# A change to a kernel

A Trainium2 kernel in raw Bass for eight cores. Each change is traced through the code before it is run; then its result is given, and at the end why.

## The inputs

From the reference program:

~~~python
D_MODEL = 2048
BATCH = 1
SEQ = 512
DEPTH = 1
CHUNK = 64
Q_BLOCK = 128
HEAD_DIM = 128
N_HEADS = D_MODEL // HEAD_DIM
A_HEADS = N_HEADS // 4
A_SUB = HEAD_DIM // 2
B_HEADS = N_HEADS // 2
B_KV_HEADS = B_HEADS // 4
WINDOW = 128
W_CHUNKS = WINDOW // CHUNK
C_HEADS = N_HEADS - A_HEADS - B_HEADS
IDX_HEADS = 8
IDX_DIM = 64
TOPK_MAX = 256
NUM_BUCKETS = 32
MAX_DISTANCE = 128
D_FF = 5632
CONV_W = 3
EPS = 1e-6
A_Q = A_HEADS * 2 * A_SUB
A_V = A_HEADS * HEAD_DIM
B_Q = B_HEADS * HEAD_DIM
B_KV = B_KV_HEADS * HEAD_DIM
C_Q = C_HEADS * HEAD_DIM
C_KV = HEAD_DIM
C_IQ = IDX_HEADS * IDX_DIM
IN_SIZES = (A_Q, A_Q, A_V, B_Q, B_KV, B_KV, C_Q, C_KV, C_KV, C_IQ, IDX_DIM, IDX_HEADS)
SPLIT_POINTS = tuple(int(s) for s in np.cumsum(IN_SIZES)[:-1])
D_IN = int(sum(IN_SIZES))
kernel_name = 'hybrid_parallel_heads_chunk_causal_encoder'
_drawn_inputs = setup_inputs
def setup_inputs(seed: int = 0) -> dict:
    key = jax.random.key(seed)
    ks = jax.random.split(key, 24)
    def nrm(k, shape, s):
        return jax.random.normal(k, shape, jnp.float32) * s
    def gain(k, shape):
        return 1.0 + 0.05 * jax.random.normal(k, shape, jnp.float32)
    return {
        'x': nrm(ks[0], (BATCH, SEQ, D_MODEL), 1.0),
        'rel_bias': nrm(ks[1], (NUM_BUCKETS, N_HEADS), 0.3),
        'norm1_g': gain(ks[2], (DEPTH, D_MODEL)),
        'w_in': nrm(ks[3], (DEPTH, D_MODEL, D_IN), D_MODEL ** -0.5),
        'a_q_norm': gain(ks[4], (DEPTH, A_SUB)),
        'a_k_norm': gain(ks[5], (DEPTH, A_SUB)),
        'a_lambda_q1': nrm(ks[6], (DEPTH, A_SUB), 0.1),
        'a_lambda_k1': nrm(ks[7], (DEPTH, A_SUB), 0.1),
        'a_lambda_q2': nrm(ks[8], (DEPTH, A_SUB), 0.1),
        'a_lambda_k2': nrm(ks[9], (DEPTH, A_SUB), 0.1),
        'a_subln': gain(ks[10], (DEPTH, HEAD_DIM)),
        'b_q_norm': gain(ks[11], (DEPTH, HEAD_DIM)),
        'b_k_norm': gain(ks[12], (DEPTH, HEAD_DIM)),
        'b_sinks': nrm(ks[13], (DEPTH, B_HEADS), 0.5),
        'c_q_norm': gain(ks[14], (DEPTH, HEAD_DIM)),
        'c_k_norm': gain(ks[15], (DEPTH, HEAD_DIM)),
        'w_out': nrm(ks[16], (DEPTH, D_MODEL, D_MODEL), D_MODEL ** -0.5),
        'norm2_g': gain(ks[17], (DEPTH, D_MODEL)),
        'w_up': nrm(ks[18], (DEPTH, D_MODEL, 2 * D_FF), D_MODEL ** -0.5),
        'conv_w': nrm(ks[19], (DEPTH, CONV_W, D_FF), CONV_W ** -0.5),
        'conv_b': nrm(ks[20], (DEPTH, D_FF), 0.02),
        'w_down': nrm(ks[21], (DEPTH, D_FF, D_MODEL), D_FF ** -0.5),
    }
def setup_inputs(seed=0):
    import zlib
    import numpy as np
    out = dict(_drawn_inputs(seed))
    spreads = {}
    factors = {'a_q_norm': 2.92,
     'a_lambda_q1': 157.688,
     'a_lambda_k2': 135.146,
     'b_q_norm': 8.0,
     'b_k_norm': 8.0,
     'b_sinks': 8.0,
     'c_q_norm': 8.0,
     'c_k_norm': 8.0,
     'conv_b': 5.46,
     'a_subln': 3.111,
     'a_lambda_k1': 5.055}
    for name, (base, spread) in spreads.items():
        noise = np.random.default_rng([zlib.crc32(name.encode()), seed]).standard_normal(out[name].shape)
        drawn = base * np.exp(spread * noise) if base else spread * noise
        out[name] = __import__('jax').numpy.asarray(drawn.astype(out[name].dtype))
    for name, factor in factors.items():
        out[name] = (out[name] * factor).astype(out[name].dtype)
    return out
~~~

## The kernel

This version passes the check below. Parts that the changes do not touch are left out, as marked.

~~~python
import math
import numpy as np
import concourse.bass as bass
from concourse import mybir
F32 = mybir.dt.float32
F32R = mybir.dt.float32r
ALU = mybir.AluOpType
ACT = mybir.ActivationFunctionType
AX = mybir.AxisListType
CORES = 8
P = 128
SEQ, D = 512, 2048
CHUNK = 64
HD = 128
A_SUB = HD // 2
IDX_HEADS, IDX_DIM = 8, 64
TOPK = 128
BUCKETS = 32
D_FF = 5632
# ... lines 20 to 24 left out
OWN = SEQ // CORES
ROWS = OWN + CONV_W - 1
TT = SEQ // P
KT = D // P
BLK = 512
COLS = D // BLK
HEADS = D // HD
SUPER = D_FF // BLK
FT = D_FF // P
BIAS_SPAN = 640
B_KEYS = 256
B_SLOT = SEQ - B_KEYS
MAX_DISTANCE = 128
FAR = (SEQ - ROWS + 1 - MAX_DISTANCE) // 4 * 4
B_NEAR = SEQ - 3 * CHUNK
W_IN_BLOCKS = [
# ... lines 41 to 50 left out
BLOCK = {name: b for b, (name, _, _) in enumerate(W_IN_BLOCKS)}
NORMS = {"ckv": (1, 128), "ak": (8, 64), "bkv": (2, 128), "aq": (8, 64), "cq": (4, 128), "bq0": (4, 128), "bq1": (4, 128)}
G1, G2, PA_Q, PA_K, PB_Q, PB_K, PC_Q, PC_K, PA_SUB, N_PARAMS = 0, 16, 32, 33, 34, 35, 36, 37, 38, 39
# ... lines 54 to 58 left out
OUT_TILES = [(g[0] + 2 * j, c) for g in GROUPS[:2] for c in range(COLS) for j in range(2)]
OUT_COLS_AT = len(OUT_TILES)
OUT_TILES += [(g[0] + 2 * j, c) for c in range(COLS) for g in GROUPS[2:] for j in range(2)]
OUT_COL_TILES = (len(OUT_TILES) - OUT_COLS_AT) // COLS
PAIRS = KT // 2
IN_TILES = PAIRS * len(W_IN_BLOCKS)
CKV_FIRST = 2
IN_ORDER = [(BLOCK["ckv"], j) for j in range(CKV_FIRST)]
for j in range(PAIRS):
    IN_ORDER += [(BLOCK["iq"], j)] + [(BLOCK["ckv"], j + CKV_FIRST)] * (j + CKV_FIRST < PAIRS)
for name in ("ak", "av", "aq", "bkv", "cq", "bq0", "bq1"):
    IN_ORDER += [(BLOCK[name], j) for j in range(PAIRS)]
TILE_NO = {(W_IN_BLOCKS[b][0], j): i for i, (b, j) in enumerate(IN_ORDER)}
LAST_OF = {b: TILE_NO[name, PAIRS - 1] for name, b in BLOCK.items()}
# ... lines 73 to 78 stand in the diff
UP_AT = OUT_AT + len(OUT_TILES)
DOWN_AT = UP_AT + 2 * PAIRS * SUPER
DOWN_PAIRS = FT // 2
TILES = DOWN_AT + COLS * DOWN_PAIRS
OUT_PARTS = [(c, slice(c * BLK, (c + 1) * BLK)) for c in range(COLS - 1)]
OUT_PARTS += [(COLS - 1, slice(n, n + BLK // 2)) for n in (D - BLK, D - BLK // 2)]
HI_RING = 5
AHEAD = HI_RING - 1
SOFT_RING, PT_RING, OT_RING = 4, 2, 3
SQ_RING = 8
# ... lines 89 to 96 stand in the diff
    return sum(n for _, n in W_IN_BLOCKS[IN_ORDER[i][0]][1]) if i < IN_TILES else BLK
def parts_of(i):
    return 4 if i < IN_TILES and W_IN_BLOCKS[IN_ORDER[i][0]][2] else 2
def program_steps():
# ... lines 101 to 104 left out
    for part, at in enumerate((1.25, 3, 6.75, 10)):
# ... lines 106 to 109 left out
    for name, norm, root, scale, turn, apart in (("ckv", 16.25, 17, 17.75, 19, 0.25), ("ak", 24, 25, 26, 28, 0.25), ("bkv", 48, 49.5, 52.5, 56, 0.5)):
# ... lines 111 to 125 left out
    for h in range(IDX_HEADS):
        put(19.25 + 0.5 * h, ("index", h))
    for r in range(TOPK // 8):
# ... lines 129 to 135 stand in the diff
    slots = [50, 52, 54, 56, 57.75, 59, 60.25, 64, 65.5, 67, 68.5, 70, 71.25, 72.75, 74, 75.25, 76.5, 78.75, 79.75, 80.75, 81.75, 82.75,
             83.75, 84.75]
    in_slot = GROUPS[0] + [None] * 3 + GROUPS[1] + [None] * 2 + HEAD_ORDER[8:] + [None] * 3
    in_slot = [HEAD_ORDER.index(f) if f is not None else None for f in in_slot]
    for s, at in enumerate(slots):
# ... lines 141 to 154 left out
    for c in range(COLS):
        at = OUT_AT + OUT_COLS_AT + OUT_COL_TILES * (c + 1)
# ... lines 157 to 167 left out
    for s in range(SUPER):
        at = UP_AT + 2 * PAIRS * (s + 1)
# ... lines 170 to 174 left out
    for n, (c, _) in enumerate(OUT_PARTS):
        at = DOWN_AT + DOWN_PAIRS * (c + 1)
# ... lines 177 to 210 left out
def shared_uses(steps):
    uses, former, at = {}, {}, 0
    banks = [4, 5, 6]
    one = {"ss", "rstd1q", "iw", "kturn", "ikturn", "qturn", "index", "turn", "values", "mix", "oturn", "xturn", "hturn", "hsum", "dup", "gturn", "uturn", "dfold"}
    for s in steps:
# ... lines 216 to 218 left out
        for part in range(need):
            b = banks[at % len(banks)]
            uses.setdefault(s, []).append((b, former.get(b), at + 1))
# ... lines 222 to 228 stand in the diff
    assert uses[("ss",)][0][1] is None
    nth, seen = {}, {}
    for s in steps:
# ... lines 232 to 239 left out
    for b in EVAC_ORDER:
        tiles = W_IN_BLOCKS[b][2]
# ... lines 242 to 244 left out
    for _, _, tiles in W_IN_BLOCKS:
# ... lines 246 to 251 left out
    at = (nc.sbuf_base + 63) // 64 * 64
# ... lines 253 to 258 left out
    def tensor(name, shape, dt, offset):
        return nc.alloc_sbuf_tensor_at(name, [P, *shape], dt, offset=offset)
    TILE = 2 * BLK * 4
    acts_at = place(2 * KT * SEQ * 4)
    hi_at = place(HI_RING * TILE)
    KEYS_SIZE = 26624
    keys_at = place(KEYS_SIZE)
    EARLY_SIZE = (TT * BLK + 2 * SEQ) * 4
    early_at = place(EARLY_SIZE)
    rows_at = place((HEADS + PT_RING * 4) * ROWS * 4 + SEQ * 4)
    natq_at = place(BLK * 4)
    late_at = place(2 * OT_RING * 4 * ROWS * 4)
# ... lines 271 to 278 left out
    par = tensor("par", [N_PARAMS], F32, place(N_PARAMS * 4))
    kmask_at = place(SEQ * 4)
    kmask_ac = tensor("kmask_ac", [SEQ], F32, kmask_at)
# ... lines 282 to 287 left out
    sink_exp, inv_sum, sinks, neg_sinks = column("sink_exp", 8), column("inv_sum", 8), column("sinks", 8), column("neg_sinks", 8)
    ratio = column("ratio", 8)
    far_bias = column("far_bias", HEADS)
    lam_sum, lam_exp, neg_lam = column("lam_sum", 2), column("lam_exp", 2), column("neg_lam", 2)
    ss2, ss2_sum, rstd2, flag = column("ss2", 4), column("ss2_sum", 1), column("rstd2", 1), column("flag", 1)
    rstd2g, rstd2_dup, halo_ss = column("rstd2g", 1), column("rstd2_dup", 1), column("halo_ss", 1)
# ... lines 294 to 329 stand in the diff
    MIX = 2 * 4 * ROWS * 4
    mixed = [tensor(f"mixed{n}", [2, 4, ROWS], F32, a) for n, a in enumerate((late_at + KT * ROWS * 4, pT_at))]
    assert 2 * OT_RING * 4 * ROWS * 4 >= KT * ROWS * 4 + MIX and PT_RING * 4 * ROWS * 4 >= MIX
# ... lines 333 to 345 left out
    x_sq = tensor("x_sq", [SQ_RING, TT, P], F32, keys_at)
# ... lines 347 to 350 left out
    x2T = tensor("x2T", [KT, ROWS], F32, X2_AT)
# ... lines 352 to 359 left out
    xq_own = tensor("xq_own", [KT, ROWS], F32, late_at)
# ... lines 361 to 364 left out
    g_nat = tensor("g_nat", [BLK], F32, late_at)
    d_nat = tensor("d_nat", [2, BLK], F32, late_at)
    u_nat = tensor("u_nat", [BLK], F32, late_at + 2048)
# ... lines 368 to 385 stand in the diff
    bias_dram = nc.dram_tensor("bias_dram", (HEADS, BIAS_SPAN), F32, kind="Internal").ap()
    def sem(name):
        return nc.alloc_semaphore(name)
    x_in = [sem(f"x_in{j}") for j in range(PAIRS)]
    x_second_in, last_half_in = sem("x_second_in"), sem("last_half_in")
    raw_in = {a: sem(f"raw_in{n}") for n, a in enumerate(used)}
# ... lines 392 to 397 left out
    x_hi_ready, x_ready, x_squared, sq_summed, ss_rows_ready = (sem("x_hi_ready"), sem("x_ready"), sem("x_squared"), sem("sq_summed"),
# ... lines 399 to 402 left out
    hi_ready, lo_ready, pair_done, in_full, in_evac, shared_full = (sem("hi_ready"), sem("lo_ready"), sem("pair_done"), sem("in_full"),
# ... lines 404 to 412 left out
    xq_ready, pad_ready, own_copied, rows_evac = sem("xq_ready"), sem("pad_ready"), sem("own_copied"), sem("rows_evac")
# ... lines 414 to 435 left out
    def wide(ap):
        return ap.bitcast(F32)
# ... lines 438 to 448 left out
        return nat[:, step[2], 0:g * w], (g, w), k_ss[:, step[2] * g:(step[2] + 1) * g]
    def every_head(rows, heads, size):
# ... lines 451 to 457 stand in the diff
    LAST_K_NORM = ("knorm", BLOCK["bkv"], TT - 1)
    def squares_of(step):
        return squares_first if norm_no[step] <= norm_no[LAST_K_NORM] else squares_then
    norm_no = {s: n for n, s in enumerate(s for s in steps if s[0] in ("knorm", "qnorm", "onorm"))}
    def tiles_evacuated(b, n=None):
        tiles = W_IN_BLOCKS[b][2]
        return evacs_before[b] + (n + 1 if n is not None else len(tiles) if tiles else 1)
    block = nc.Block()
    block.__enter__()
# ... lines 467 to 496 stand in the diff
                sp.dma_start(sinks[:], sinks_in).then_inc(lam_loaded, 16)
# ... lines 498 to 505 stand in the diff
        sp.wait_ge(stored, 16 * len(OUT_PARTS))
    @block.gpsimd
    def _(pool):
        pool.dma_start(hot[0:BUCKETS, :], one_hot).then_inc(table_loaded, 16)
        pool.dma_start(table[0:BUCKETS, :], rel_bias).then_inc(table_loaded, 16)
# ... lines 511 to 533 left out
        def inverse_root(out_ap, sums, n, ready):
            rows, cols = sums.shape
            first = OWN if sums.shape[0] == HALO else 0
# ... lines 537 to 539 left out
            nc.gpsimd.tensor_tensor(out_ap, scratch, minus_half[first:first + rows, 0:cols], ALU.pow).then_inc(ready, 1)
# ... lines 541 to 544 left out
        for step in steps:
# ... lines 546 to 552 left out
            elif kind == "kroot":
                b = step[1]
                tiles = W_IN_BLOCKS[b][2]
                g, w = NORMS[W_IN_BLOCKS[b][0]]
                pool.wait_ge(squares_used, norm_no[("knorm", b, tiles[-1])] + 1)
# ... lines 558 to 567 left out
            elif kind == "bias_load":
                dst, f0, heads, s0, near, _, logits_done = bias_tables[step[1]]
                pool.wait_ge(bias_stored, 16)
# ... lines 571 to 577 stand in the diff
                pool.wait_ge(selected, 1)
                pool.wait_ge(masks_loaded, 48)
                linked(nc.gpsimd.tensor_tensor(selection[0:ROWS, :], selection[0:ROWS, :], kmask_ac[0:ROWS, :], ALU.add))
# ... lines 581 to 598 left out
            elif kind == "resid":
                pool.wait_ge(pair_done, SOFT_END)
                pool.dma_start(resid[0:OWN, :], xq[0:OWN, :]).then_inc(resid_loaded, 16)
                pool.wait_ge(q_turned, len(q_norms))
                for c in range(COLS):
                    pool.dma_start(x_halo[HALO * c:HALO * (c + 1), :], xq[OWN:, c * BLK:(c + 1) * BLK]).then_inc(halo_loaded, 16)
                pool.dma_start(conv_par[:], conv_in).then_inc(conv_loaded, 16)
# ... lines 606 to 611 left out
            elif kind == "pad":
                pool.wait_ge(pair_done, KEYS_END)
                nc.gpsimd.memset(oT_pad[:], 0.0).then_inc(pad_ready, 1)
    @block.scalar
    def _(act):
        def copy(dst, src, ready=None, scale=1.0):
            ins = nc.scalar.activation(dst, src, ACT.Copy, scale=scale)
            if ready is not None:
                ins.then_inc(ready, 1)
        for step in steps:
# ... lines 622 to 624 left out
            if kind == "xsplit":
                k = step[1]
                j = k // 2
# ... lines 628 to 640 stand in the diff
            elif kind == "ss":
                act.wait_ge(sq_summed, KT // COL_GROUPS)
                copy(ss_rows[:], bank[uses[("ss",)][0][0]][:], ss_rows_ready)
# ... lines 644 to 646 left out
            elif kind == "evac":
                b = step[1]
                name, _, tiles = W_IN_BLOCKS[b]
                last = LAST_OF[b] + 1
                if name in ROW_BLOCKS:
                    act.wait_ge(q_turned, q_norms.index(b))
                    act.wait_ge(pair_done, last)
                    copy(natq[0:OWN, :], bank[ROW_BLOCKS[name][0]][0:OWN, :], own_copied)
                    continue
                if tiles is None:
                    act.wait_ge(pair_done, last)
# ... lines 658 to 667 left out
                for m, t in enumerate(tiles):
                    if m < len(tiles) - 1:
                        act.wait_ge(in_full, full_before[b] + m + 1)
                    else:
                        act.wait_ge(pair_done, last)
# ... lines 673 to 686 left out
            elif kind in ("knorm", "qnorm", "onorm"):
# ... lines 688 to 690 left out
                else:
                    name, _, tiles = W_IN_BLOCKS[step[1]]
                    if name in ROW_BLOCKS:
                        act.wait_ge(rows_evac, list(ROW_BLOCKS).index(name) + 1)
                    else:
                        act.wait_ge(in_evac, tiles_evacuated(step[1], tiles.index(step[2]) if tiles else None))
# ... lines 697 to 779 left out
            elif kind == "gevac":
                s = step[1]
                act.wait_ge(pair_done, UP_AT + 2 * PAIRS * (s + 1))
# ... lines 783 to 796 left out
            elif kind == "gelu":
                act.wait_ge(conv_ready, n)
                nc.scalar.activation(gelu_g[:], conv[:], ACT.Gelu).then_inc(gelu_ready, 1)
            elif kind == "uevac":
                s = step[1]
                act.wait_ge(pair_done, UP_AT + 2 * PAIRS * s + PAIRS)
# ... lines 803 to 807 left out
            elif kind == "devac":
                c = step[1]
                act.wait_ge(pair_done, DOWN_AT + DOWN_PAIRS * (c + 1))
# ... lines 811 to 817 left out
    def _(dve):
# ... lines 819 to 826 left out
        for step in steps:
# ... lines 828 to 830 left out
            if kind == "xsplit":
                k = step[1]
                dve.wait_ge(x_hi_ready, k + 1)
# ... lines 834 to 840 stand in the diff
                dve.wait_ge(hi_ready, i + 1)
                slot, m = slot_of[i], width(i)
                v.tensor_tensor(w_lo[slot][:, :, 0:m], w_raw[slot][:, :, 0:m], wide(w_hi[:, i % HI_RING, :, 0:m]),
                                ALU.subtract).then_inc(lo_ready, 1)
# ... lines 845 to 851 stand in the diff
                edge = natq[OWN:ROWS, :]
                dve.wait_ge(q_turned, q_norms.index(step[1]))
                dve.wait_ge(pair_done, LAST_OF[step[1]] + 1)
                linked(v.tensor_copy(edge, halo[0:HALO, :]))
                dve.wait_ge(own_copied, list(ROW_BLOCKS).index(name) + 1)
                linked(v.tensor_tensor(natq[0:OWN, :], own[OWN:, :], natq[0:OWN, :], ALU.add))
                settle()
                for g in range(1, COL_GROUPS):
                    first = P // COL_GROUPS * g
# ... lines 861 to 869 left out
            elif kind == "lam":
                for col, scale in ((PA_Q, -A_SUB ** -0.5), (PB_Q, -HD ** -0.5), (PC_Q, -HD ** -0.5)):
                    v.tensor_scalar(par[:, col:col + 1], par[:, col:col + 1], scale, None, ALU.mult)
                v.tensor_scalar(par[:, PA_SUB:PA_SUB + 1], par[:, PA_SUB:PA_SUB + 1], 1.0 - LAM_INIT, None, ALU.mult).then_inc(par_ready, 1)
# ... lines 874 to 883 left out
            elif kind == "ss":
                dve.wait_ge(shared_full, shared_value)
                v.tensor_copy(ss_x[:], bank[shared][:, 0:TT]).then_inc(ss_taken, 1)
# ... lines 887 to 892 left out
            elif kind in ("knorm", "qnorm", "onorm"):
                src, (g, w), sums = norm_source(step)
                dve.wait_ge(squares_ready, norm_no[step] + 1)
                v.tensor_reduce(sums, squares_of(step)[0:src.shape[0], 0:g * w].rearrange("p (g w) -> p g w", g=g), AX.X,
                                ALU.add).then_inc(squares_used, 1)
            elif kind == "kscale":
                _, b, t = step
                g, w = NORMS[W_IN_BLOCKS[b][0]]
                dve.wait_ge(k_rstd_ready, k_norms.index(b) + 1)
# ... lines 902 to 909 left out
            elif kind == "iqturn":
                for part, (b, _, _) in enumerate(uses[step]):
                    dve.wait_ge(iq_hi_ready, part + 1)
                    lo = iq_stack[IDX_DIM:, 4 * part:4 * part + 4, :]
                    v.tensor_tensor(lo, heads4(b)[IDX_DIM:], wide(lo), ALU.subtract).then_inc(iq_ready, 1)
# ... lines 915 to 940 left out
            elif kind == "scores":
# ... lines 942 to 944 left out
                if grp == "b":
                    keys, biases, first = B_KEYS, bias_b[(f - 4) // 4][0:ROWS, f % 4, :], neg_sinks[0:ROWS, f - 4:f - 3]
# ... lines 947 to 994 left out
            elif kind == "ohalo":
# ... lines 996 to 998 left out
                for g in range(COL_GROUPS):
                    first = P // COL_GROUPS * g
# ... lines 1001 to 1014 left out
            elif kind == "xgain":
# ... lines 1016 to 1018 left out
                own = bank[x_bank][:, 0:4 * OWN].rearrange("p (j r) -> p j r", j=4)
                v.tensor_tensor(x2T[:, 4 * c:4 * c + 4, 0:OWN], own, over(par[:, G2 + 4 * c:G2 + 4 * c + 4], 4, OWN), ALU.mult).then_inc(x2_ready, 1)
            elif kind == "root2":
                dve.wait_ge(resid_squared, COLS)
                v.tensor_reduce(ss2_sum[0:OWN, :], ss2[0:OWN, :], AX.X, ALU.add).then_inc(ss2_summed, 1)
# ... lines 1024 to 1055 left out
            elif kind == "dfold":
                dve.wait_ge(shared_full, shared_value)
                cols = resid[0:OWN, OUT_PARTS[step[1]][1]]
                v.tensor_tensor(cols, bank[shared][0:OWN, 0:cols.shape[1]], cols, ALU.add).then_inc(out_ready, 1)
    @block.tensor
    def _(pe):
# ... lines 1062 to 1065 left out
        def three(o, l_hi, l_lo, r_hi, r_lo, start, stop):
            nc.tensor.matmul(o, l_hi, r_hi, start=start, stop=False)
            nc.tensor.matmul(o, l_hi, r_lo, start=False, stop=False)
            return nc.tensor.matmul(o, l_lo, r_hi, start=False, stop=stop)
        def loaded(i, part):
# ... lines 1071 to 1093 stand in the diff
            if part == 0:
                pe.wait_ge(lo_ready, i + 1)
                if first:
# ... lines 1097 to 1099 left out
            if part == 1:
                ins.then_inc(pair_done, 1)
        def mm(i, part):
            if i < IN_TILES:
                b, j = IN_ORDER[i]
                name, _, tiles = W_IN_BLOCKS[b]
                if name in ROW_BLOCKS:
                    if part == 0:
                        banks = ROW_BLOCKS[name]
                        if j == 0:
                            pe.wait_ge(xq_ready, 1)
# ... lines 1111 to 1113 left out
                        own_rows(i, banks[0], j == 0, j == PAIRS - 1, lambda k: xq_own[:, 2 * j + k, 0:OWN])
                        if j % 2:
                            halo_rows(i, banks[1], j == 1, j == PAIRS - 1, lambda n, k: xq_own[:, 2 * (j - 1 + n) + k, OWN:])
# ... lines 1117 to 1124 stand in the diff
                    pe.wait_ge(lo_ready, i + 1)
                if b == 0 and part % 2 == 0:
                    pe.wait_ge(x_ready, 2 * j + 2 if part or j == PAIRS - 1 else 2 * j + 1)
                last, m = j == PAIRS - 1, width(i)
                order = [(t, k) for t in tiles for k in range(2)] if last else [(t, k) for k in range(2) for t in tiles]
                for t, k in order[part * len(order) // 4:(part + 1) * len(order) // 4]:
# ... lines 1131 to 1137 stand in the diff
                if part == 3:
                    ins.then_inc(pair_done, 1)
            elif i < UP_AT:
# ... lines 1141 to 1156 left out
            elif i < DOWN_AT:
                s, n = divmod(i - UP_AT, 2 * PAIRS)
                half, j = divmod(n, PAIRS)
# ... lines 1160 to 1164 left out
                if half == 1:
                    b = GATE_BANKS[s % 2]
                    if part == 0:
                        loaded(i, 0)
# ... lines 1169 to 1175 stand in the diff
                elif part == 0:
                    b = UP_BANKS[s % 2]
                    if j == 0:
# ... lines 1179 to 1190 left out
        def transpose_rows(b, src, n, rows=ROWS):
# ... lines 1192 to 1195 left out
        for step in steps:
# ... lines 1197 to 1214 left out
            elif kind == "sumsq":
                part = step[1]
                pe.wait_ge(x_squared, COL_GROUPS * (part + 1))
# ... lines 1218 to 1228 left out
            elif kind == "rstd1q":
                pe.wait_ge(rstd1_ready, 1)
                nc.tensor.matmul(bank[shared][0:ROWS, 0:1], ident[:, P - ROWS:], rstd1[:, TT - 1:TT], start=True, stop=True).then_inc(shared_full, 1)
            elif kind == "iw":
                pe.wait_ge(in_evac, TT)
                nc.tensor.matmul(bank[shared][0:ROWS, 0:IDX_HEADS], reverse[:], nat[:, TT - 1, 256:256 + IDX_HEADS],
                                 start=True, stop=True).then_inc(shared_full, 1)
            elif kind == "kturn":
                _, b, j = step
                tiles = W_IN_BLOCKS[b][2]
# ... lines 1239 to 1250 left out
                pe.wait_ge(in_evac, tiles_evacuated(BLOCK["iq"]))
# ... lines 1252 to 1303 left out
            elif kind == "xturn":
                c = step[1]
                pe.wait_ge(resid_ready, c + 1)
                transpose_rows(shared, resid[:, c * BLK:(c + 1) * BLK], 4, OWN).then_inc(shared_full, 1)
# ... lines 1308 to 1325 left out
            elif kind == "dfold":
                pe.wait_ge(d_evac, n)
                c, cols = OUT_PARTS[step[1]]
                half = d_nat[:, c % 2, cols.start % BLK:(cols.stop - 1) % BLK + 1]
                nc.tensor.matmul(bank[shared][:, 0:half.shape[1]], fold[:], half, start=True, stop=True).then_inc(shared_full, 1)
    block.__exit__(None, None, None)
def masks(core):
    slot = np.arange(SEQ)[None, :]
    row = np.arange(ROWS)[:, None]
    first = OWN * (core + 1) - SEQ
# ... lines 1336 to 1341 left out
def bucket_one_hot():
    rel = np.arange(BIAS_SPAN) - (SEQ - 1)
    half, exact = BUCKETS // 2, BUCKETS // 4
# ... lines 1345 to 1349 left out
def kernel(**inputs):
# ... lines 1351 to 1354 left out
    def tiles(w):
        return w.reshape(-1, 2, P, w.shape[-1]).transpose(0, 2, 1, 3)
    def block_cols(b):
        return np.concatenate([a["w_in"][:, c:c + n] for c, n in W_IN_BLOCKS[b][1]], axis=1)
# ... lines 1359 to 1371 stand in the diff
        "lam": np.broadcast_to(np.stack([a[n] for n in ("a_lambda_q1", "a_lambda_k1", "a_lambda_q2", "a_lambda_k2")]), (P, 4, A_SUB)),
        "sinks": np.broadcast_to(a["b_sinks"], (P, len(a["b_sinks"]))),
        "far_bias": np.broadcast_to(a["rel_bias"][BUCKETS // 2 - 1], (P, HEADS)),
# ... lines 1375 to 1379 left out
    for core in range(CORES):
# ... lines 1381 to 1383 left out
        own = {
            "xT": keys.T.reshape(PAIRS, 2, P, TT, P).transpose(0, 2, 3, 1, 4),
            "xq": rows,
        }
# ... lines 1388 to 1394 stand in the diff
    trunk_kernel(nc, *args)
    r = run_bass_kernel_spmd(nc, [{f"in_{n}": m[n] for n in names} for m in in_maps], core_ids=list(range(CORES)))
    return np.concatenate([r.results[core]["out"][::-1] for core in range(CORES)]).reshape(1, SEQ, D)
~~~

## The check

Each version is built for the chip and then run in the instruction-level simulator with its race detector on. The run must end, and the outputs must be finite and agree with the reference within bounds. A version can fail by a data race, a semaphore race, a deadlock, NaN or inf, wrong values, a read of memory that it has not written, or a refusal by the build. The simulator fills memory that was never written with NaN and refuses most reads of bytes that still belong to an earlier tile.

## Change 1, to the kernel above

~~~diff
--- before.py
+++ after.py
@@ -73,6 +73,8 @@
 EVAC_ORDER = sorted(LAST_OF, key=LAST_OF.get)
 Q_BANK = {"iq": 7, "aq": 7}
 ROW_BLOCKS = {"cq": (0, 7), "bq0": (1, 2), "bq1": (7, 3)}
+WIDE_BLOCKS = [BLOCK[name] for name in ROW_BLOCKS]
+NARROW = [b for b in range(1, len(W_IN_BLOCKS)) if b not in WIDE_BLOCKS]
 OUT_BANKS, OUT_HALO = (0, 1, 7, 3), 2
 UP_BANKS, GATE_BANKS = (7, 2), (0, 1)
 OUT_AT = IN_TILES
@@ -89,8 +91,10 @@
 COL_GROUPS = 4
 B_HALF_END = TILE_NO["bkv", PAIRS // 2 - 1] + 1
 KEYS_END = LAST_OF[BLOCK["bkv"]] + 1
+WIDE_FROM = KEYS_END
 HALO = ROWS - OWN
 INDEX_END, XQ_BEGIN, A_END, C_END, C_SOFT_END, NAT_END, SOFT_END = 32, 45, 62, 70, 73, 57, 86
+SPARE_END = 70
 def group_of(f):
     return "a" if f < 4 else "b" if f < 12 else "c"
 def width(i):
@@ -129,7 +133,7 @@
         put(23 + 0.5 * r, ("topk", r))
     put(31.5, ("hide",))
     for n, load, parts in ((0, B_HALF_END, (46, 47)), (1, B_HALF_END, (48, 49)), (2, 52.5, (57, 58)), (3, 56.75, (62, 63)),
-                           (4, 66, (71,)), (5, 69.25, (75,))):
+                           (4, 66, (71,)), (5, SPARE_END + 0.25, (75,))):
         put(load, ("bias_load", n))
         for part, at in enumerate(parts):
             put(at, ("bias_mask", n, part))
@@ -222,7 +226,7 @@
             former[b] = (s, part)
             at += 1
     return uses
-def trunk_kernel(nc, xT, xq, w_ckv, w_in, w_out, w_up, w_down, par_in, conv_in, lam_in, sinks_in, far_in, rel_bias, one_hot,
+def trunk_kernel(nc, xT, xq, w_ckv, w_in, w_q, w_out, w_up, w_down, par_in, conv_in, lam_in, sinks_in, far_in, rel_bias, one_hot,
                  mask_ac, row_flag, out):
     steps = program_steps()
     uses = shared_uses(steps)
@@ -294,36 +298,38 @@
     ring = (nc.sbuf_usable_end - at) // TILE
     raw_at = place(ring * TILE)
     QUARTER, LO_AT = KT * P * 4, KT * SEQ * 4
-    acts_hi = tensor("acts_hi", [TT, KT, P], F32R, acts_at)
-    acts_lo = tensor("acts_lo", [TT, KT, P], F32R, acts_at + LO_AT)
-    x_raw = tensor("x_raw", [TT, KT, P], F32, acts_at + LO_AT)
-    halves = [acts_at + q * QUARTER for q in (2, 6)]
+    HALF_K = KT // 2
+    acts_hi = tensor("acts_hi", [2, TT, HALF_K, P], F32R, acts_at)
+    acts_lo = tensor("acts_lo", [2, TT, HALF_K, P], F32R, acts_at + LO_AT)
+    x_raw = tensor("x_raw", [2, TT, HALF_K, P], F32, acts_at + LO_AT)
+    def all_quarters(acts, k, n=1):
+        half, first = divmod(k, HALF_K)
+        return acts[:, half, :, first, :] if n == 1 else acts[:, half, :, first:first + n, :]
+    def quarter(acts, t, k):
+        return acts[:, k // HALF_K, t, k % HALF_K, :]
+    def both_halves(first, then, half):
+        return [acts_at + n * LO_AT + half * LO_AT // 2 + q * QUARTER // 2 for n in range(2) for q in range(first, then)]
+    halves = both_halves(2, 3, 0)
     bias = [tensor(f"bias{n}", [2, SEQ], F32, a) for n, a in enumerate(halves)]
-    bias_b = [tensor(f"bias_b{n}", [4, B_KEYS], F32, a) for n, a in enumerate(halves)]
+    bias_b = [tensor(f"bias_b{n}", [4, B_KEYS], F32, a) for n, a in enumerate((halves[0], raw_at))]
     soft = [tensor(f"soft{n}", [SOFT_RING // 2, SEQ], F32, a + QUARTER // 2) for n, a in enumerate(halves)]
     soft_b = tensor("soft_b", [SOFT_RING, B_KEYS], F32, halves[0] + QUARTER // 2)
     def slots(start, end):
         return [start + n * TILE for n in range((end - start) // TILE)]
     X2_AT = early_at + 4096 - KT * ROWS * 4
     assert X2_AT >= keys_at + 24576 and early_at == keys_at + KEYS_SIZE
-    def half_done(name, quarter_list, half):
-        places = [acts_at + q * QUARTER + half * QUARTER // 2 for q in quarter_list]
-        return TILE_NO[name, PAIRS // 2 * (half + 1) - 1] + 1, [a for p in places for a in slots(p, p + QUARTER // 2)]
-    more_slots = {}
-    for name, quarter_list in (("av", (0, 1, 4, 5)),):
-        for half in range(2):
-            done, places = half_done(name, quarter_list, half)
-            more_slots[done] = more_slots.get(done, []) + places
-    for done, places in ((INDEX_END, slots(early_at + 8192, early_at + EARLY_SIZE)), (A_END, slots(keys_at, keys_at + 16384)),
-                         (NAT_END, slots(early_at + 4096, early_at + 8192)), (C_END, slots(keys_at + 16384, keys_at + 20480)), (C_SOFT_END, slots(halves[1] + QUARTER // 2, halves[1] + QUARTER)),
-                         (SOFT_END, slots(keys_at + 20480, keys_at + 24576) + slots(halves[0], halves[0] + QUARTER) + slots(halves[1], halves[1] + QUARTER // 2)),
-                         (KEYS_END, slots(hi_at + TILE, hi_at + HI_RING * TILE)),
-                         (KEYS_END + 1, [a for q in (3, 7) for a in slots(acts_at + q * QUARTER, acts_at + (q + 1) * QUARTER)]),
-                         (UP_AT, slots(hi_at, hi_at + TILE))):
-        more_slots[done] = more_slots.get(done, []) + places
-    last_use = {a: UP_AT + 16 * 4 * n + 16 for n, a in enumerate(slots(keys_at, keys_at + FT * OWN * 4 + TILE - 1))}
-    early_slots = slots(late_at, late_at + 2 * OT_RING * 4 * ROWS * 4)
-    last_use |= {a: XQ_BEGIN for a in early_slots}
+    late_slot = slots(late_at, late_at + 2 * OT_RING * 4 * ROWS * 4)
+    ring_slots = slots(raw_at, raw_at + ring * TILE)
+    half_ends = [TILE_NO["av", PAIRS // 2 * (half + 1) - 1] + 1 for half in range(2)]
+    gated_from = {keys_at + n * TILE: UP_AT + 16 * 4 * n + 16 for n in range(3)}
+    SPARE = ring_slots[0]
+    wide_places = [(half_ends[half], a, TILES) for half in range(2) for a in both_halves(0, 1, half)]
+    wide_places += [(KEYS_END, hi_at + n * TILE, TILES) for n in (1, 3)]
+    wide_places += [(KEYS_END + 1, a, TILES) for a in both_halves(2, 3, 1)]
+    wide_places += [(A_END, a, min(gated_from.get(b, TILES) for b in (a, a + TILE))) for a in (keys_at, keys_at + 2 * TILE)]
+    wide_places += [(C_SOFT_END, halves[1], TILES), (SOFT_END, halves[0], TILES)]
+    single_places = [(INDEX_END, early_at + 2 * TILE, TILES), (NAT_END, early_at + TILE, TILES), (C_END, keys_at + 4 * TILE, TILES),
+                     (SOFT_END, keys_at + 5 * TILE, TILES), (SOFT_END, SPARE, TILES), (UP_AT, hi_at, TILES)]
     qT = tensor("qT", [HEADS, ROWS], F32, rows_at)
     pT_at = rows_at + HEADS * ROWS * 4
     pT = tensor("pT", [PT_RING, 4, ROWS], F32, pT_at)
@@ -368,18 +374,43 @@
     gelu_g = tensor("gelu_g", [4, OWN], F32, late_at + 4096)
     conv = tensor("conv", [4, OWN], F32, late_at + 4096 + 4 * OWN * 4)
     w_hi = tensor("w_hi", [HI_RING, 2, BLK], F32R, hi_at)
-    free = [(a, 0) for a in early_slots + slots(raw_at, raw_at + ring * TILE)]
-    slot_of, use_of, wait_of, used = [], [], [], {}
-    for i in range(TILES):
-        address, done = free[i]
+    free = [(a, 0) for a in late_slot + ring_slots]
+    slot_of, use_of, wait_of, landing_of, used = [], [], [], [], {}
+    def take(i, address, done, landing):
         slot_of.append(address)
         wait_of.append(done)
-        used[address] = used.get(address, 0) + 1
-        use_of.append(used[address])
-        for more in [address] + more_slots.get(i + 1, []):
-            if len(free) <= last_use.get(more, TILES):
-                free.append((more, i + 1))
+        landing_of.append(landing)
+        used[address] = used.get(address, 0) + (landing == address)
+        use_of.append(used[landing])
+    for i in range(WIDE_FROM):
+        address, done = free[i]
+        take(i, address, done, address)
+        if address not in late_slot or len(free) <= XQ_BEGIN:
+            free.append((address, i + 1))
+    left = {a: done for a, done in free[WIDE_FROM:] if a in ring_slots}
+    wide_places += [(max(left[a], left[a + TILE]), a, TILES) for a in ring_slots[1::2]]
+    single_places.append((left[SPARE], SPARE, SPARE_END))
+    for i in range(WIDE_FROM, TILES, 2):
+        double = min(p for p in wide_places if i + 2 <= p[2])
+        singles = sorted(p for p in single_places if i + 2 <= p[2])[:2]
+        if len(singles) == 2 and singles[1][0] < double[0]:
+            for n, (done, address, end) in enumerate(singles):
+                take(i + n, address, done, address)
+                single_places.remove((done, address, end))
+                single_places.append((i + 2, address, end))
+        else:
+            done, address, end = double
+            apart = i + 2 == TILES
+            for n in range(2):
+                take(i + n, address + n * TILE, done, address + n * TILE * apart)
+            wide_places.remove(double)
+            wide_places.append((i + 2, address, end))
     w_raw = {a: tensor(f"w_raw{n}", [2, BLK], F32, a) for n, a in enumerate(used)}
+    w_two = {a: tensor(f"w_two{n}", [4, BLK], F32, a) for n, a in enumerate(sorted({p[1] for p in wide_places}))}
+    def tile_of(i):
+        first = 2 * (slot_of[i] != landing_of[i])
+        wide = i >= WIDE_FROM and landing_of[i] in landing_of[i - 1:i] + landing_of[i + 1:i + 2]
+        return w_two[landing_of[i]][:, first:first + 2, :] if wide else w_raw[slot_of[i]][:]
     split_slots = list(dict.fromkeys(slot_of[:KEYS_END]))
     w_lo = {a: tensor(f"w_lo{n}", [2, BLK], F32R, a) for n, a in enumerate(split_slots)}
     bank = [nc.alloc_psum_tensor(f"bank{b}", [P, BLK], F32) for b in range(8)]
@@ -451,7 +482,7 @@
         return rows.rearrange("p (a s) -> p a s", a=1).to_broadcast([ROWS, heads, size])
     bias_tables = [(bias[n][0:ROWS], 2 * n, 2, 0, FAR, kmask_ac, 0) for n in range(2)]
     bias_tables += [(bias[n][0:ROWS], 12 + 2 * n, 2, 0, FAR, selection, 4 * (n + 1)) for n in range(2)]
-    bias_tables += [(bias_b[n][0:ROWS], 4 + 4 * n, 4, B_SLOT, B_NEAR, kmask_ac, 8 + 2 * (n + 1)) for n in range(2)]
+    bias_tables += [(bias_b[n][0:ROWS], 4 + 4 * n, 4, B_SLOT, B_NEAR, kmask_ac, 10 * (n == 0)) for n in range(2)]
     B_FIRST = soft_no[8]
     def soft_rows(a):
         return soft_b[:, a % SOFT_RING, :] if a >= B_FIRST else soft[a % SOFT_RING // 2][:, a % 2, :]
@@ -467,30 +498,37 @@
     @block.sync
     def _(sp):
         def load_tile(i):
+            b, j = IN_ORDER[i]
             if wait_of[i]:
                 sp.wait_ge(pair_done, wait_of[i])
-            if i < IN_TILES:
-                b, j = IN_ORDER[i]
-                src = w_in[(b - 1) * PAIRS + j] if b else w_ckv[j]
+            sp.dma_start(w_raw[slot_of[i]][:, :, 0:width(i)], w_in[NARROW.index(b) * PAIRS + j] if b else w_ckv[j]).then_inc(raw_in[landing_of[i]], 16)
+        def load_two(i):
+            sp.wait_ge(pair_done, max(wait_of[i:i + 2]))
+            if i < OUT_AT:
+                src = w_q[(i - WIDE_FROM) // 2]
             elif i < UP_AT:
-                src = w_out[i - OUT_AT]
+                src = w_out[(i - OUT_AT) // 2]
             elif i < DOWN_AT:
-                src = w_up[i - UP_AT]
+                src = w_up[(i - UP_AT) // 2]
             else:
-                src = w_down[i - DOWN_AT]
-            if i < TILES - 1:
-                sp.dma_start(w_raw[slot_of[i]][:, :, 0:width(i)], src).then_inc(raw_in[slot_of[i]], 16)
+                src = w_down[(i - DOWN_AT) // 2]
+            if landing_of[i] == landing_of[i + 1]:
+                sp.dma_start(w_two[slot_of[i]][:], src).then_inc(raw_in[landing_of[i]], 16)
+                return
+            sp.dma_start(w_raw[slot_of[i]][:], src[:, 0:2, :]).then_inc(raw_in[landing_of[i]], 16)
+            if i + 2 < TILES:
+                sp.dma_start(w_raw[slot_of[i + 1]][:], src[:, 2:4, :]).then_inc(raw_in[landing_of[i + 1]], 16)
             else:
                 for k in range(2):
-                    sp.dma_start(w_raw[slot_of[i]][:, k, :], src[:, k, :]).then_inc(last_half_in if k else raw_in[slot_of[i]], 16)
-        sp.dma_start(x_raw[:, :, 0, :], xT[0, :, :, 0, :]).then_inc(x_in[0], 16)
+                    sp.dma_start(w_raw[slot_of[i + 1]][:, k, :], src[:, 2 + k, :]).then_inc(last_half_in if k else raw_in[landing_of[i + 1]], 16)
+        sp.dma_start(all_quarters(x_raw, 0), xT[0, :, :, 0, :]).then_inc(x_in[0], 16)
         sp.dma_start(par[:], par_in).then_inc(par_loaded, 16)
         load_tile(0)
-        sp.dma_start(x_raw[:, :, 1, :], xT[0, :, :, 1, :]).then_inc(x_second_in, 16)
+        sp.dma_start(all_quarters(x_raw, 1), xT[0, :, :, 1, :]).then_inc(x_second_in, 16)
         for i in range(1, TILE_NO["iq", PAIRS - 1] + 1):
             b, j = IN_ORDER[i]
             if b == BLOCK["ckv"]:
-                sp.dma_start(x_raw[:, :, 2 * j:2 * j + 2, :], xT[j]).then_inc(x_in[j], 16)
+                sp.dma_start(all_quarters(x_raw, 2 * j, 2), xT[j]).then_inc(x_in[j], 16)
             load_tile(i)
             if i == TILE_NO["iq", 0]:
                 sp.dma_start(lam_rows[:], lam_in).then_inc(lam_loaded, 16)
@@ -498,8 +536,10 @@
         sp.dma_start(kmask_ac[0:ROWS, :], mask_ac).then_inc(masks_loaded, 16)
         sp.dma_start(flag[0:ROWS, :], row_flag).then_inc(masks_loaded, 16)
         sp.dma_start(far_bias[:], far_in).then_inc(masks_loaded, 16)
-        for i in range(TILE_NO["iq", PAIRS - 1] + 1, TILES):
+        for i in range(TILE_NO["iq", PAIRS - 1] + 1, WIDE_FROM):
             load_tile(i)
+        for i in range(WIDE_FROM, TILES, 2):
+            load_two(i)
         for n, (_, cols) in enumerate(OUT_PARTS):
             sp.wait_ge(out_ready, n + 1)
             sp.dma_start(out[:, cols], resid[0:OWN, cols]).then_inc(stored, 16)
@@ -571,7 +611,7 @@
                 if logits_done:
                     pool.wait_ge(logits_ready, logits_done)
                 else:
-                    pool.wait_ge(pair_done, B_HALF_END)
+                    pool.wait_ge(pair_done, SPARE_END if step[1] == 5 else B_HALF_END)
                 src = bass.AP(tensor=bias_dram.tensor, offset=f0 * BIAS_SPAN + near, ap=[[1, ROWS], [BIAS_SPAN, heads], [1, SEQ - near]])
                 pool.dma_start(dst[:, :, near - s0:], src).then_inc(bias_loaded[step[1]], 16)
             elif kind == "hide":
@@ -628,13 +668,13 @@
                 act.wait_ge(x_second_in if k == 1 else x_in[j], 16)
                 if k == 0:
                     act.wait_ge(par_loaded, 16)
-                copy(acts_hi[:, :, k, :], x_raw[:, :, k, :], x_hi_ready, par[:, G1 + k:G1 + k + 1])
+                copy(all_quarters(acts_hi, k), all_quarters(x_raw, k), x_hi_ready, par[:, G1 + k:G1 + k + 1])
                 if k >= SQ_RING:
                     act.wait_ge(sq_summed, (k - SQ_RING) // COL_GROUPS + 1)
-                nc.scalar.activation(x_sq[:, k % SQ_RING], x_raw[:, :, k, :], ACT.Square).then_inc(x_squared, 1)
+                nc.scalar.activation(x_sq[:, k % SQ_RING], all_quarters(x_raw, k), ACT.Square).then_inc(x_squared, 1)
             elif kind == "split":
                 i = step[1]
-                act.wait_ge(raw_in[slot_of[i]], 16 * use_of[i])
+                act.wait_ge(raw_in[landing_of[i]], 16 * use_of[i])
                 if i >= HI_RING:
                     act.wait_ge(pair_done, i - HI_RING + 1)
                 copy(w_hi[:, i % HI_RING, :, 0:width(i)], w_raw[slot_of[i]][:, :, 0:width(i)], hi_ready)
@@ -834,7 +874,7 @@
                 dve.wait_ge(x_squared, k + 1)
                 if k == 0:
                     dve.wait_ge(par_loaded, 16)
-                v.scalar_tensor_tensor(acts_lo[:, :, k, :], x_raw[:, :, k, :], par[:, G1 + k:G1 + k + 1], wide(acts_hi[:, :, k, :]),
+                v.scalar_tensor_tensor(all_quarters(acts_lo, k), all_quarters(x_raw, k), par[:, G1 + k:G1 + k + 1], wide(all_quarters(acts_hi, k)),
                                        ALU.mult, ALU.subtract).then_inc(x_ready, 1)
             elif kind == "split":
                 i = step[1]
@@ -845,7 +885,7 @@
             elif kind == "xq":
                 dve.wait_ge(pair_done, XQ_BEGIN + 1)
                 own = slice(P - ROWS, P)
-                v.tensor_tensor(xq_own[:], wide(acts_hi[:, TT - 1, :, own]), wide(acts_lo[:, TT - 1, :, own]), ALU.add).then_inc(xq_ready, 1)
+                v.tensor_tensor(xq_own.rearrange("p (h k) r -> p h k r", h=2), wide(acts_hi[:, :, TT - 1, :, own]), wide(acts_lo[:, :, TT - 1, :, own]), ALU.add).then_inc(xq_ready, 1)
             elif kind == "evac" and W_IN_BLOCKS[step[1]][0] in ROW_BLOCKS:
                 name = W_IN_BLOCKS[step[1]][0]
                 own, halo = (bank[b] for b in ROW_BLOCKS[name])
@@ -1071,23 +1111,23 @@
             if part and i == TILES - 1:
                 pe.wait_ge(last_half_in, 16)
             elif part == 0:
-                pe.wait_ge(raw_in[slot_of[i]], 16 * use_of[i])
+                pe.wait_ge(raw_in[landing_of[i]], 16 * use_of[i])
         def two_halves(i, b, lhs, first, last):
             for k in range(2):
                 loaded(i, k)
-                ins = nc.tensor.matmul(bank[b][OWN * k:OWN * (k + 1), :], lhs(k), w_raw[slot_of[i]][:, k, :], start=first, stop=last)
+                ins = nc.tensor.matmul(bank[b][OWN * k:OWN * (k + 1), :], lhs(k), tile_of(i)[:, k, :], start=first, stop=last)
             ins.then_inc(pair_done, 1)
         def own_rows(i, b, first, last, own_of):
             loaded(i, 0)
             for k in range(2):
-                ins = nc.tensor.matmul(bank[b][OWN * k:OWN * (k + 1), :], own_of(k), w_raw[slot_of[i]][:, k, :], start=first, stop=last)
+                ins = nc.tensor.matmul(bank[b][OWN * k:OWN * (k + 1), :], own_of(k), tile_of(i)[:, k, :], start=first, stop=last)
             return ins
         def halo_rows(i, b, first, last, halo_of):
             for n in range(2):
                 for k in range(2):
                     stationary = halo_of(n, k)
                     at = P // COL_GROUPS * (2 * n + k)
-                    ins = nc.tensor.matmul(bank[b][at:at + stationary.shape[-1], :], stationary, w_raw[slot_of[i - 1 + n]][:, k, :], start=first, stop=last)
+                    ins = nc.tensor.matmul(bank[b][at:at + stationary.shape[-1], :], stationary, tile_of(i - 1 + n)[:, k, :], start=first, stop=last)
                 ins.then_inc(pair_done, 1)
         def rows_pair(i, part, product, b, first, last, emptied_by):
             k = part
@@ -1117,8 +1157,8 @@
                     return
                 if tiles is None:
                     def product(k, hi, lo, start, stop):
-                        return three(bank[Q_BANK[name]][0:ROWS, :], acts_hi[:, TT - 1, 2 * j + k, P - ROWS:],
-                                     acts_lo[:, TT - 1, 2 * j + k, P - ROWS:], hi, lo, start, stop)
+                        return three(bank[Q_BANK[name]][0:ROWS, :], quarter(acts_hi, TT - 1, 2 * j + k)[:, P - ROWS:],
+                                     quarter(acts_lo, TT - 1, 2 * j + k)[:, P - ROWS:], hi, lo, start, stop)
                     rows_pair(i, part, product, Q_BANK[name], j == 0, j == PAIRS - 1, (in_evac, tiles_evacuated(b)))
                     return
                 if part == 0:
@@ -1131,7 +1171,7 @@
                     if j == 0 and k == 0:
                         fresh(t)
                         acc_emptied[t] = (in_evac, tiles_evacuated(b, tiles.index(t)))
-                    ins = three(bank[t][:, 0:m], acts_hi[:, t, 2 * j + k, :], acts_lo[:, t, 2 * j + k, :], w_hi[:, i % HI_RING, k, 0:m],
+                    ins = three(bank[t][:, 0:m], quarter(acts_hi, t, 2 * j + k), quarter(acts_lo, t, 2 * j + k), w_hi[:, i % HI_RING, k, 0:m],
                                 w_lo[slot_of[i]][:, k, 0:m], j == 0 and k == 0, last and k == 1)
                     if last and k == 1 and t != tiles[-1]:
                         ins.then_inc(in_full, 1)
@@ -1169,7 +1209,7 @@
                         if j == 0:
                             fresh(b)
                             acc_emptied[b] = (g_evac, s + 1)
-                    ins = nc.tensor.matmul(bank[b][0:ROWS, :], x2T[:, 2 * j + part, :], w_raw[slot_of[i]][:, part, :],
+                    ins = nc.tensor.matmul(bank[b][0:ROWS, :], x2T[:, 2 * j + part, :], tile_of(i)[:, part, :],
                                            start=j == 0 and part == 0, stop=j == PAIRS - 1 and part == 1)
                     if part == 1:
                         ins.then_inc(pair_done, 1)
@@ -1359,13 +1399,16 @@
     w_out = np.stack([tiles(a["w_out"][f * HD:(f + 2) * HD, c * BLK:(c + 1) * BLK])[0] for f, c in OUT_TILES])
     w_up = tiles(a["w_up"]).reshape(PAIRS, P, 2, 2, SUPER, BLK)[:, :, :, ::-1].transpose(4, 3, 0, 1, 2, 5).reshape(-1, P, 2, BLK)
     w_down = tiles(a["w_down"]).reshape(DOWN_PAIRS, P, 2, COLS, BLK).transpose(3, 0, 1, 2, 4).reshape(-1, P, 2, BLK)
+    def two_by_two(w):
+        return w.reshape(-1, 2, P, 2, BLK).transpose(0, 2, 1, 3, 4).reshape(-1, P, 4, BLK)
     def gain(name):
         v = a[name]
         return (np.concatenate([v, v]) if len(v) < P else v).reshape(-1, P).T
     shared = {
         "w_ckv": tiles(block_cols(0)),
-        "w_in": np.concatenate([tiles(block_cols(b)) for b in range(1, len(W_IN_BLOCKS))]),
-        "w_out": w_out, "w_up": w_up, "w_down": w_down,
+        "w_in": np.concatenate([tiles(block_cols(b)) for b in NARROW]),
+        "w_q": two_by_two(np.concatenate([tiles(block_cols(b)) for b in WIDE_BLOCKS])),
+        "w_out": two_by_two(w_out), "w_up": two_by_two(w_up), "w_down": two_by_two(w_down),
         "par": np.concatenate([gain(n) for n in ("norm1_g", "norm2_g", "a_q_norm", "a_k_norm", "b_q_norm", "b_k_norm", "c_q_norm",
                                                  "c_k_norm", "a_subln")], axis=1),
         "conv": np.concatenate([a["conv_w"], a["conv_b"][None]]).reshape(4, FT, P).transpose(2, 1, 0),
@@ -1388,7 +1431,7 @@
         own["mask_ac"], own["row_flag"] = masks(core)
         in_maps.append(shared | {n: np.ascontiguousarray(v) for n, v in own.items()})
     nc = bacc.Bacc("TRN2", target_bir_lowering=False, num_devices=CORES, dynamic_dma_scratch_size=4096)
-    names = ["xT", "xq", "w_ckv", "w_in", "w_out", "w_up", "w_down", "par", "conv", "lam", "sinks", "far_bias", "rel_bias", "one_hot",
+    names = ["xT", "xq", "w_ckv", "w_in", "w_q", "w_out", "w_up", "w_down", "par", "conv", "lam", "sinks", "far_bias", "rel_bias", "one_hot",
              "mask_ac", "row_flag"]
     args = [nc.dram_tensor(f"in_{n}", in_maps[0][n].shape, F32, kind="ExternalInput").ap() for n in names]
     args.append(nc.dram_tensor("out", (OWN, D), F32, kind="ExternalOutput").ap())
~~~

### Trace

1. The diff in order.
 - New lists WIDE_BLOCKS and NARROW; WIDE_FROM = KEYS_END; SPARE_END = 70. Bias table 5 loads at step 70.25.
 - New input `w_q`. `acts_hi`, `acts_lo` and `x_raw` become [2, TT, 8, P], with accessors. `halves`, `bias`, `soft` and `bias_b` move, with `bias_b[1]` going to `raw_at`.
 - The slot lists become `wide_places` and `single_places`. A new allocator adds `take`, `landing_of`, `w_two` and `tile_of`.
 - `bias_tables` and the Pool wait change. SP gets `load_two`.
 - ACT, DVE and PE operands are rewritten. The host packs weights two by two.

2. Numbers. The nine input blocks give IN_TILES = 72: ckv/iq 0–15, ak 16–23, av 24–31, aq 32–39, bkv 40–47, cq 48–55, bq0 56–63, bq1 64–71. So WIDE_FROM = 48, OUT_AT = 72, UP_AT = 72+32 = 104, DOWN_AT = 104+176 = 280, TILES = 368. Every boundary is even, so a pair (i, i+1) never straddles two weight tensors.

3. Activation layout. The half stride is 4·8·128·4 = 16384, the t stride 4096, and LO_AT 32768. `all_quarters(x_raw, 2j, 2)` is [P,4,2,128] and matches `xT[j]` [P,TT,2,P]; 2j and 2j+1 share a half because 8 is even. `quarter(acts, 3, k)[:, P-ROWS:]` is [P,66], as before. For `xq` the sources are [P,2,8,66] and the output `xq_own` is split (h k) with h=2, so k = 8h+k' agrees. In-place `acts_lo` over `x_raw` still uses the same bytes for each k.

4. Do `bias` and `soft` land on live activations? `halves` = acts_at+8192 and acts_at+40960, each 8192 bytes: t=2 then t=3, both for k 0–7. `bias` takes t=2. Its load waits `pair_done` ≥ 44, which is bkv j=3 complete; av and aq ended earlier. `soft` takes t=3, which the `xq` add reads after `pair_done` 46. The first scores step stands at 50, and its product comes from PE after tile 48, where PE executes `pe.wait_ge(xq_ready, 1)`. The add has therefore finished before the first soft row is written.

5. The rest of the activations. `both_halves(0, 1, half)` covers t=0,1 at 28 (av j=3 done) and at 32. `both_halves(2, 3, 1)` covers t=2,3 for k 8–15 at 49; count 49 comes from a cq matmul behind the `xq_ready` wait. These and `halves` tile the 65536 bytes without overlap.

6. `halves[1]` now returns as one 8192-byte slot at C_SOFT_END = 73, whereas `bias[1]` was held to 86 before. Is `bias[1]` finished? Its last contents are table 3, heads 14 and 15, and the old code reused those bytes after logits 12. `soft[1]` last holds row 11, the twelfth logits, and was already free at 73. Row 11 is made by adding `bias[1]`, so freeing row 11 comes later than the last read of `bias[1]`. The b heads use `bias_b[0]` and `raw_at`.

7. `bias_b[1]`, 4·256·4 = 4096 bytes, sits at SPARE = `ring_slots[0]`. The allocator offers SPARE only while i+2 ≤ 70, so tiles up to 69. Table 5 has `logits_done` 0, so Pool takes the else branch and waits `pair_done` ≥ 70. Its mask runs at 75, before the eighteenth scores slot at 78.75. SPARE returns at 86, the same bound the old b-table bytes had. Pool at 70.25 needs only tiles 0–69, so no cycle appears.

8. Allocator, first phase. `free` starts with late plus R ring slots. Each trip appends one, except late once `len(free)` > 45. `free[i]` always exists, late serves no tile above 45, and `free[48:]` holds each ring address once. A ring pair waits on the larger of its two counts.
 `ring_slots[1::2]` with `left[a + TILE]` needs R odd; some placements are left out, so R cannot be formed.

9. Second phase. At i=48 the smallest double is 28 (av, half 0), giving slots a and a+4096 with landing a. `used[a]` becomes 1, `used[a+TILE]` stays 0 but has its key, and both `use_of` are 1. One DMA adds 16 to `raw_in[a]`, and both tiles wait for 16. Doubles at 28, 28, 32 and 32 and the ring, hi and t=2,3 pairs come before reuse, so counts waited on trail the tile index. No load waits for its own tile. Can both SPARE entries be picked together? Before 70, SPARE's first entry and early+8192 sort before 86; from i=70 the first is filtered out.

10. Mixed use of a semaphore. A ring address a had its own loads in phase one, so `used[a]` carries on from that count. Its next DMA waits until both old tiles are consumed, and PE's waits stand behind the ACT waits through `hi_ready` and `lo_ready`. Two increments in flight on one `raw_in` are excluded, which the Trainium skill's DMA page demands, since a partial count does not identify the data.

11. The last pair, i=366. If double, `apart` is true and landings are a and a+TILE, each incremented. `load_two` issues src[:, 0:2] once, then two halves, the second on `last_half_in`. `loaded(367, 1)` waits on that semaphore. `tile_of` finds no equal neighbour and uses `w_raw`, the same bytes.

12. `tile_of` in the middle. The first tile of a double finds its landing in i+1 and takes planes 0:2; the second finds it in i-1 and takes 2:4. `halo_rows` calls `tile_of(i - 1 + n)` and works whatever the parity. `w_two` keys are built after the loop, but each removed address is re-added.

13. Gated bytes. `keys_at` as a double ends at min(120, 184) = 120, so its last tile is 119 at the latest; the first gated write follows `pair_done` 120. keys_at+8192 ends at 248. Hi slots 1–4 at 48 follow the last split tile, 47. The remaining singles keep their old gates: 32, 57, 70, 86, 104.

14. Host packing. `reshape(-1,2,P,2,BLK).transpose(0,2,1,3,4)` gives plane 2·tile+k, matching `tile_of`. `w_q` holds cq, bq0, bq1, the order of tiles 48–71, each 512 wide. `w_in` is indexed by `NARROW.index(b)` and stacked in that order. `names` and the signature insert `w_q` at the same place.

15. Weighing. No lifetime, count or index fault emerged. The riskiest new accesses are the soft rows over t=3, closed by `pe.wait_ge(xq_ready, 1)`, and `bias_b[1]` on SPARE, closed by the wait for 70 with the allocator's bound. What remains is the parity of the ring, settled in unseen lines. The forecast is a pass.

Verdict before the run: it passes the check (chance of passing: 86 in 100).

### Result

The version passed the check. It also gave the right result on a Trainium2 chip.

## Why change 1 passed

A near version read memory that it had not written, or went out of bounds:

~~~text
RuntimeError: Attempt to read data for sbuf tensor w_raw20_159 (id: 116) accessed memory that's potentially conflicting with
  - w_two0_188 (line 264, 
~~~

From that version to this one:

~~~diff
--- before.py
+++ after.py
@@ -408,4 +408,8 @@
     w_raw = {a: tensor(f"w_raw{n}", [2, BLK], F32, a) for n, a in enumerate(used)}
     w_two = {a: tensor(f"w_two{n}", [4, BLK], F32, a) for n, a in enumerate(sorted({p[1] for p in wide_places}))}
+    def tile_of(i):
+        first = 2 * (slot_of[i] != landing_of[i])
+        wide = i >= WIDE_FROM and landing_of[i] in landing_of[i - 1:i] + landing_of[i + 1:i + 2]
+        return w_two[landing_of[i]][:, first:first + 2, :] if wide else w_raw[slot_of[i]][:]
     split_slots = list(dict.fromkeys(slot_of[:KEYS_END]))
     w_lo = {a: tensor(f"w_lo{n}", [2, BLK], F32R, a) for n, a in enumerate(split_slots)}
@@ -1112,10 +1116,10 @@
             for k in range(2):
                 loaded(i, k)
-                ins = nc.tensor.matmul(bank[b][OWN * k:OWN * (k + 1), :], lhs(k), w_raw[slot_of[i]][:, k, :], start=first, stop=last)
+                ins = nc.tensor.matmul(bank[b][OWN * k:OWN * (k + 1), :], lhs(k), tile_of(i)[:, k, :], start=first, stop=last)
             ins.then_inc(pair_done, 1)
         def own_rows(i, b, first, last, own_of):
             loaded(i, 0)
             for k in range(2):
-                ins = nc.tensor.matmul(bank[b][OWN * k:OWN * (k + 1), :], own_of(k), w_raw[slot_of[i]][:, k, :], start=first, stop=last)
+                ins = nc.tensor.matmul(bank[b][OWN * k:OWN * (k + 1), :], own_of(k), tile_of(i)[:, k, :], start=first, stop=last)
             return ins
         def halo_rows(i, b, first, last, halo_of):
@@ -1124,5 +1128,5 @@
                     stationary = halo_of(n, k)
                     at = P // COL_GROUPS * (2 * n + k)
-                    ins = nc.tensor.matmul(bank[b][at:at + stationary.shape[-1], :], stationary, w_raw[slot_of[i - 1 + n]][:, k, :], start=first, stop=last)
+                    ins = nc.tensor.matmul(bank[b][at:at + stationary.shape[-1], :], stationary, tile_of(i - 1 + n)[:, k, :], start=first, stop=last)
                 ins.then_inc(pair_done, 1)
         def rows_pair(i, part, product, b, first, last, emptied_by):
@@ -1206,5 +1210,5 @@
                             fresh(b)
                             acc_emptied[b] = (g_evac, s + 1)
-                    ins = nc.tensor.matmul(bank[b][0:ROWS, :], x2T[:, 2 * j + part, :], w_raw[slot_of[i]][:, part, :],
+                    ins = nc.tensor.matmul(bank[b][0:ROWS, :], x2T[:, 2 * j + part, :], tile_of(i)[:, part, :],
                                            start=j == 0 and part == 0, stop=j == PAIRS - 1 and part == 1)
                     if part == 1:
~~~

The easiest place to break was the view through which PE reads a double slot. `load_two` fills it with one DMA, `sp.dma_start(w_two[slot_of[i]][:], src)`. `w_raw` tensors still cover the same bytes, because `used` gains a key for both halves.

The near version's matmuls read `w_raw[slot_of[i]][:, k, :]`. The simulator refused that: the read through `w_raw20_159` "accessed memory that's potentially conflicting with" `w_two0_188`. The bytes were right, but they belonged to the tensor that wrote them. The deciding rule, most reads of bytes last written under another tensor are refused, comes from the message and the stated check.

`tile_of` satisfies it. For i ≥ 48 whose landing equals a neighbour's, it returns `w_two[landing_of[i]]`, planes 0:2 or 2:4. Otherwise it returns `w_raw`, the name `load_two` writes for two singles and for the split last pair. A pair with two different landings does not match a neighbouring pair by accident: a slot comes back with the count `i + 2`, doubles with smaller counts are still waiting, and two singles are taken only if both their counts are below the smallest double's, so the next pair gets slots freed earlier.

Lifetimes hold as well. `bias_b[1]` on SPARE has Pool's wait for `SPARE_END`, 70, and the allocator stops SPARE at tile 69 until 86. The t=3 soft rows lie behind `pe.wait_ge(xq_ready, 1)`. The version also gave the right result on the chip.

The trace in hindsight. The forecast was right. Step 12 decided it, with step 11: `tile_of` takes planes 0:2 or 2:4 of `w_two`, and falls back to `w_raw` for the last pair. The trace checked the planes and the matching name, but never said that a `w_raw` read of those bytes would be refused; "the same bytes" in step 11 is not what the checker asks.

Step 10 is brief: in "PE's waits stand behind the ACT waits through `hi_ready` and `lo_ready`" the ACT waits are those for the split tiles, and PE comes to its own `raw_in` waits after its `lo_ready` waits for them. From 48 on, `loaded` waits on `raw_in` directly.

Steps 8 and 15 left the ring's parity open; the build settles that every name formed exists. Steps 4 and 7 placed scores and products by step numbers whose `mm` issue order is partly left out.

To carry over. When one DMA begins to fill two neighbouring slots through a new wider tensor over the same bytes, check that every reader uses the tensor that wrote them, and that pairs loaded singly still use the old name.
